# A change to a kernel

A Trainium2 kernel in Tile. Each change is traced through the code before it is run; then its result is given, and at the end why.

## The inputs

From the reference program:

~~~python
D_MODEL = 1024
BATCH = 1
SEQ = 512
DEPTH = 2
GRID_W = 64
CTX_LEN = 256
N_EVEN = (DEPTH + 1) // 2
N_ODD = DEPTH // 2
LAST_EVEN = (DEPTH - 1) - (DEPTH - 1) % 2
EPS = 1e-6
N_MOD = 9
D_FF = 2816
A_HEADS = D_MODEL // 256
A_HEAD_DIM = 64
A_V_DIM = 2 * A_HEAD_DIM
A_WIDTH = A_HEADS * A_V_DIM
Q_BLOCK = 128
ROPE_BASE = 10000.0
ROPE_FREQS = A_HEAD_DIM // 4
B_GROUPS = D_MODEL // 256
B_GROUP_CH = 128
B_WIDTH = B_GROUPS * B_GROUP_CH
B_CHUNK = 128
Q_COLS = A_HEADS * 2 * A_HEAD_DIM
K_COLS = A_HEADS * 2 * A_HEAD_DIM
V_COLS = A_HEADS * A_V_DIM
Z_COLS = 2 * B_WIDTH
IN_COLS = Q_COLS + K_COLS + V_COLS + Z_COLS
MIX_WIDTH = A_WIDTH + B_WIDTH
C_GROUPS = 4
C_GROUP_CH = D_MODEL // C_GROUPS
kernel_name = "hybrid_diffattn_gmlp_fnet_macaron_dit"
_first_inputs = setup_inputs
_narrow_inputs = setup_inputs
~~~

The reference program's inputs, by name, type and shape:

~~~text
x: float32 [1, 512, 1024]
c: float32 [1, 1024]
ctx: float32 [1, 256, 1024]
c_ctx: float32 [1024]
ada_w: float32 [2, 1024, 9216]
ada_b: float32 [2, 9216]
ffn_w_gu: float32 [2, 2, 1024, 5632]
ffn_w_down: float32 [2, 2, 2816, 1024]
mix_w_in: float32 [1, 1024, 2560]
mix_w_out: float32 [1, 1024, 1024]
diff_lambda: float32 [1, 4, 64]
diff_subln_g: float32 [1, 128]
sgu_norm_g: float32 [1, 4, 128]
sgu_norm_b: float32 [1, 4, 128]
sgu_w: float32 [1, 4, 128, 128]
sgu_b: float32 [1, 4, 128]
fourier_w_out: float32 [1, 1024, 1024]
fourier_b_out: float32 [1, 1024]
final_norm_g: float32 [1024]
~~~

## The kernel

This version passes the check below.

~~~python
from contextlib import ExitStack, contextmanager
from functools import partial
import numpy as np
import concourse.bass as bass
import concourse.tile as tile
from concourse import mybir
from concourse._compat import with_exitstack
from concourse.masks import make_identity
F32 = mybir.dt.float32
F32R = mybir.dt.float32r
BF16 = mybir.dt.bfloat16
AF = mybir.ActivationFunctionType
ALU = mybir.AluOpType
AX = mybir.AxisListType
PSUM = bass.MemoryType.PSUM
P = 128
D = 1024
KD = D // P
T = 512
TC = 256
DFF = 2816
NJ = DFF // P
NMOD = 9
EPS = 1e-6
LAM_INIT = 0.2
SLOTS, TEMPS, WEIGHTS, KEPT = 56, 7, 3, 3
TAIL_FIRST, TAIL_SPLIT = 6, 4
NORM_AT, MOD_AT = 2, 3
DOWN_AT = (0, 0, 0, 0, 3, 0)
ADA0 = dict(early=4, late=4, first_down=2, down=1, ctx=1)
ADA1 = dict(begin=2, end=20, a=2.2, b=3)
FILL = (1.3, 0.5)
EXPAND_AT = (0, 1, 2, 5)
OUT_W_AT = (2, 2, 3, 4, 5, 6, 7, 7)
@with_exitstack
def kernel_body(ctx, tc, a):
    nc = tc.nc
    cpool = ctx.enter_context(tc.tile_pool(name="cpool", bufs=1))
    spool = ctx.enter_context(tc.tile_pool(name="spool", bufs=SLOTS))
    wpool = ctx.enter_context(tc.tile_pool(name="wpool", bufs=WEIGHTS))
    pairs = ctx.enter_context(tc.tile_pool(name="pairs", bufs=2, space=PSUM))
    singles = ctx.enter_context(tc.tile_pool(name="singles", bufs=4, space=PSUM))
    tpool_ = ctx.enter_context(tc.tile_pool(name="tpool_", bufs=TEMPS))
    def slot(shape, dtype, name):
        return spool.tile(shape, dtype, tag="s", name=name)
    def temp(shape, dtype, name):
        return tpool_.tile(shape, dtype, tag="t", name=name)
    ident = cpool.tile([P, P], F32, name="ident")
    make_identity(nc, ident)
    ones_d = cpool.tile([P, P], F32, name="ones_d")
    warm = cpool.tile([P, 1], F32, name="warm")
    ones_e = cpool.tile([P, P], F32, name="ones_e")
    nc.vector.memset(ones_d, 1.0 / D)
    nc.vector.memset(ones_e, 1.0 / P)
    eps_t = cpool.tile([P, 1], F32, name="eps_t")
    nc.vector.memset(eps_t, EPS)
    eps_p = cpool.tile([P, P], F32, name="eps_p")
    nc.vector.memset(eps_p, EPS)
    NV = 2 * 72 + 8 + 8 + 1
    vecs = cpool.tile([P, NV], F32, name="vecs")
    ab = [vecs[:, l * 72:(l + 1) * 72] for l in range(2)]
    fb = vecs[:, 144:152]
    fng = vecs[:, 152:160]
    subg = vecs[:, 160:161]
    modx = [cpool.tile([P, 72], F32, name=f"modx{l}") for l in range(2)]
    modc = cpool.tile([P, 40], F32, name="modc")
    lam = cpool.tile([P, 1], F32, name="lam")
    g08 = cpool.tile([P, 1], F32, name="g08")
    mfb = cpool.tile([P, 8], F32, name="mfb")
    uid = [0]
    def nm(s):
        uid[0] += 1
        return f"{s}_{uid[0]}"
    DVE, ACT, SP = mybir.EngineType.DVE, mybir.EngineType.Activation, mybir.EngineType.SP
    def mark(*engines):
        traced = nc.cur_bb.bb.instructions
        return [next(i for i in reversed(traced) if i.engine == e) for e in engines or (DVE, ACT)]
    @contextmanager
    def behind(last):
        with ExitStack() as st:
            for i in last or ():
                st.enter_context(tc.issue_after(i))
            yield
    fill_in = []
    def bank(name):
        if fill_in:
            return fill_in[0]
        return singles.tile([P, 512], F32, tag="ps", name=nm(name))
    def banks(name):
        return pairs.tile([P, 2, 512], F32, tag="pp", name=nm(name))
    def halves(n, name):
        return [t[:, q:q + 256] for t in [bank(name) for _ in range(n // 2)] for q in (0, 256)]
    def ends(q, k, nk):
        return k == 0 and q % 2 == 0, k == nk - 1 and q % 2 == 1
    def split(src, shape, mk, name):
        hi = mk(shape, F32R, nm(name + "h"))
        lo = mk(shape, F32R, nm(name + "l"))
        nc.scalar.copy(hi, src)
        nc.vector.tensor_tensor(lo, src, hi.bitcast(F32), ALU.subtract)
        return hi, lo
    def load_w(src, shape, keep=False, pin=None):
        n = int(np.prod(shape[1:]))
        if keep:
            assert n <= 512
            raw = wpool.tile([P, 512], F32, tag="rk", name=nm("rk"), bufs=KEPT)
            wl = slot([P, 512], F32R, nm("ws"))
            wh = slot([P, 512], F32R, nm("ws"))
        else:
            wl = wpool.tile([P, 1024], F32R, tag="wl", name=nm("wl"))
            wh = wpool.tile([P, 1024], F32R, tag="wh", name=nm("wh"))
            raw = wpool.tile([P, 1024], F32, tag="raw", name=nm("raw"))
        out = []
        for t in (raw, wh, wl):
            t = t[:, :n]
            if len(shape) == 3:
                t = t.rearrange("p (k c) -> p k c", k=shape[1])
            out.append(t)
        raw, wh, wl = out
        nc.sync.dma_start(raw, src)
        nc.scalar.copy(wh, raw)
        with behind(pin):
            nc.vector.tensor_tensor(wl, raw, wh.bitcast(F32), ALU.subtract)
        return wh, wl
    def mm3(ps, w, x, first, last):
        nc.tensor.matmul(ps, w[0], x[0], start=first, stop=False)
        nc.tensor.matmul(ps, w[1], x[0], start=False, stop=False)
        nc.tensor.matmul(ps, w[0], x[1], start=False, stop=last)
    def rsqrt(v, w, eps=EPS, mk=None):
        r0 = (mk or temp)([P, w], F32, nm("r0"))
        va = temp([P, w], F32, nm("va"))
        sq = temp([P, w], F32, nm("rq"))
        nc.scalar.activation(r0, v, AF.Abs_reciprocal_sqrt, bias=eps_t)
        nc.vector.tensor_scalar(va, v, eps, None, ALU.add)
        nc.scalar.activation(sq, r0, AF.Square)
        nc.vector.scalar_tensor_tensor(sq, sq, -0.5, va, ALU.mult, ALU.mult)
        nc.vector.scalar_tensor_tensor(r0, sq, 1.5, r0, ALU.add, ALU.mult)
        return r0
    class Norm:
        def __init__(self, w):
            self.w, self.acc, self.last = w, None, None
        def add(self, x, last=False):
            sq = temp([P, self.w], F32, nm("sq"))
            nc.scalar.activation(sq, x, AF.Square)
            if self.acc is None:
                self.acc = sq
                nc.scalar.activation(warm, sq[:, 0:1], AF.Abs_reciprocal_sqrt, bias=eps_t)
            elif last:
                self.last = sq
            else:
                nc.vector.tensor_tensor(self.acc, self.acc, sq, ALU.add)
        def rstd(self, mk=None):
            ps = bank("nps")[:, :self.w]
            if self.last is not None:
                nc.tensor.matmul(ps, ones_d, self.acc, start=True, stop=False)
                nc.tensor.matmul(ps, ones_d, self.last, start=False, stop=True)
            else:
                nc.tensor.matmul(ps, ones_d, self.acc, start=True, stop=True)
            self.r = rsqrt(ps, self.w, mk=mk)
    def modulated(x, r, scale1, shift, hi, lo, w):
        t = temp([P, w], F32, nm("mt"))
        nc.vector.scalar_tensor_tensor(t, x, scale1, r, ALU.mult, ALU.mult)
        nc.scalar.activation(hi, t, AF.Identity, bias=shift)
        nc.vector.scalar_tensor_tensor(lo, t, shift, hi.bitcast(F32), ALU.add, ALU.subtract)
    class Ada:
        def __init__(self, pool, loaded=True):
            self.pool = pool
            self.cb = pool.tile([P, D], F32, tag="cb", name=nm("cb"), bufs=1)
            if loaded:
                nc.sync.dma_start(self.cb, a["cb"])
                nc.scalar.activation(self.cb, self.cb, AF.Silu)
            self.ccb = None
        def ctx(self):
            self.ccb = self.pool.tile([P, D], F32, tag="ccb", name=nm("ccb"), bufs=1)
            nc.sync.dma_start(self.ccb, a["ccb"])
            nc.scalar.activation(self.ccb, self.ccb, AF.Silu)
        def load(self, l, i):
            w = self.pool.tile([P, D], F32, tag="aw", name=nm("aw"))
            nc.sync.dma_start(w, a["adaT"][l, i])
            return w
        def dot(self, w, out, c):
            junk = self.pool.tile([P, D], BF16, tag="junk", name=nm("junk"), bufs=1)
            nc.vector.scalar_tensor_tensor(junk, w, 1.0, c, ALU.mult, ALU.mult, accum_out=out)
        def one(self, l, i, with_c=False):
            w = self.load(l, i)
            self.dot(w, modx[l][:, i:i + 1], self.cb)
            if with_c:
                self.dot(w, modc[:, i:i + 1], self.ccb)
        def fin(self, dst, l, j, k=None):
            s = slice(8 * j, 8 * j + 8) if k is None else slice(8 * j + k, 8 * j + k + 1)
            one = 1.0 if j in (1, 4, 7) else 0.0
            nc.vector.scalar_tensor_tensor(dst[:, s], dst[:, s], one, ab[l][:, s], ALU.add, ALU.add)
            if j in (2, 8):
                nc.vector.tensor_scalar(dst[:, s], dst[:, s], 0.5, None, ALU.mult)
    def col(m, j, k):
        return m[:, 8 * j + k:8 * j + k + 1]
    xs = [cpool.tile([P, T], F32, name=f"x{k}") for k in range(KD)]
    def hpair(k):
        return (slot([P, T], F32R, nm(f"hh{k}")), slot([P, T], F32R, nm(f"hl{k}")))
    def hview(h, s):
        return (h[0][:, s], h[1][:, s])
    SEG = [slice(0, 256), slice(256, 512)]
    FULL = slice(0, T)
    def residual(ps, xt, gt):
        nc.vector.scalar_tensor_tensor(xt, ps, gt, xt, ALU.mult, ALU.add)
    def down(wsrc, k0, nk, outs, hook=None):
        for m in range(KD):
            w = load_w(wsrc(m, k0, nk), [P, nk, P])
            for xt, yt, gt, wd in outs:
                ps = bank("dps")[:, :wd]
                for i in range(nk):
                    mm3(ps, (w[0][:, i], w[1][:, i]), yt(k0 + i), i == 0, i == nk - 1)
                residual(ps, xt(m), gt(m))
            if hook is not None:
                hook(m)
    def tail_w(wsrc, k0, nk):
        return [load_w(wsrc(m, k0, nk), [P, nk, P], True) for m in range(KD)]
    calls = [0]
    def down_tails(ws, k0, nk, tails, first=None):
        pending = late = None
        norm_at = DOWN_AT[calls[0]]
        calls[0] += 1
        for ti, (xt, yt, gt, wd, (each, rstd, end)) in enumerate(tails):
            if first is not None and first[ti] is not None:
                first[ti](pending[0])
                pending[1](0, TAIL_FIRST)
                late = partial(pending[1], TAIL_FIRST, KD)
                pending = None
                if len(first) > len(tails):
                    first[-1]()
            if pending is not None:
                late = partial(pending[1], TAIL_SPLIT, KD)
            for m0 in (0, 4):
                if m0 and ti == len(tails) - 1:
                    for m in range(4, KD):
                        ps = (bank("dps") if m < 6 else banks("dps")[:, 0])[:, :wd]
                        for i in range(nk):
                            mm3(ps, (ws[m][0][:, i], ws[m][1][:, i]), yt(k0 + i), i == 0, i == nk - 1)
                        residual(ps, xt(m), gt(m))
                        each(m)
                    if late is not None:
                        late()
                    break
                ps = halves(4, "dps")
                for i in range(nk):
                    for q in range(4):
                        w = ws[m0 + q]
                        mm3(ps[q], (w[0][:, i], w[1][:, i]), yt(k0 + i), *ends(q, i, nk))
                    if m0 == 0 and i == norm_at and pending is not None:
                        pending[0]()
                for q in range(4):
                    residual(ps[q], xt(m0 + q), gt(m0 + q))
                for q in range(4):
                    each(m0 + q)
                if m0 == 0 and pending is not None:
                    pending[1](0, TAIL_SPLIT)
            else:
                if late is not None:
                    late()
            pending = (rstd, end)
        return pending
    def kept(src):
        ws = [load_w(src[:, b * 4:b * 4 + 4], [P, 4, P], True) for b in range(2)]
        return lambda k: (ws[k // 4][0][:, k % 4], ws[k // 4][1][:, k % 4])
    def first_w(l, i):
        return [kept(a["wgu"][2 * l + i, j, q]) for j in range(2) for q in range(2)]
    def ffn(l, i, h, gate, tails, chunks, mid=None, ctx=None, extra=None, start=None, w1=None, ahead=None, between=None):
        li = 2 * l + i
        acts, actc = {}, {}
        def evac(g, u, wd, hi, lo):
            s = temp([P, wd], F32, nm("sil"))
            nc.scalar.activation(s, g, AF.Silu)
            p = temp([P, wd], F32, nm("prod"))
            nc.vector.tensor_tensor(p, s, u, ALU.mult)
            nc.scalar.copy(hi, p)
            nc.vector.tensor_tensor(lo, p, hi.bitcast(F32), ALU.subtract)
        def act_tiles(j):
            if j not in acts:
                acts[j] = (slot([P, T], F32R, nm("ah")), slot([P, T], F32R, nm("al")))
            return acts[j]
        def gu_x(j, w, sg, hook=None):
            wd = sg.stop - sg.start
            g = bank("g")[:, :wd]
            u = bank("u")[:, :wd]
            for o, ww in ((g, w[0]), (u, w[1])):
                for k in range(KD):
                    mm3(o, ww(k), hview(h[k], sg), k == 0, k == KD - 1)
                    if hook is not None and o is u and k == NORM_AT:
                        hook()
            hi, lo = act_tiles(j)
            evac(g, u, wd, hi[:, sg], lo[:, sg])
        pins = []
        def at_mid(mid, k):
            if k == MOD_AT:
                mid[0]()
                mid[1]()
                pins.extend(mark())
        def gu_first(nj, sg, weights, before=None, after=None):
            wd = sg.stop - sg.start
            if wd == T:
                o = [bank("gu") for _ in range(4)] + [t[:, b] for t in (banks("gu"), banks("gu")) for b in range(2)]
            else:
                o = halves(2 * nj, "gu")
            for k in range(KD):
                if before is not None:
                    before(k)
                w = weights(k)
                for i, ps in enumerate(o):
                    mm3(ps, w(i), hview(h[k], sg), *(ends(i, k, KD) if wd < T else (k == 0, k == KD - 1)))
                if after is not None:
                    after(k)
            for j in range(nj):
                hi, lo = act_tiles(j)
                evac(o[2 * j], o[2 * j + 1], wd, hi[:, sg], lo[:, sg])
        def gu_c(j, w, hook=None):
            b = bank("gc").rearrange("p (a t) -> p a t", a=2)
            for i, ww in enumerate(w):
                for k in range(KD):
                    mm3(b[:, i], ww(k), hcv(k), k == 0, k == KD - 1)
                    if hook is not None and i == 1 and k == NORM_AT:
                        hook()
            t = slot([P, 2, TC], F32R, nm("ac"))
            actc[j] = t
            evac(b[:, 0], b[:, 1], TC, t[:, 0], t[:, 1])
        def wgu(j):
            out = []
            for q in range(2):
                w = load_w(a["wgu"][li, j, q], [P, KD, P])
                out.append(lambda k, w=w: (w[0][:, k], w[1][:, k]))
            return out
        def wsrc(m, k0, nk):
            return a["wdn"][li, m][:, k0:k0 + nk]
        def hcv(k):
            return ctx["h"][k][:, 0], ctx["h"][k][:, 1]
        def yc(k):
            return actc[k][:, 0], actc[k][:, 1]
        if start is not None:
            gu_first(4, FULL, *start)
            j1 = 4
        else:
            def weights(k):
                return lambda i: w1[i](k)
            gu_first(2, SEG[0], weights, after=lambda k: at_mid(mid, k))
            gu_first(2, SEG[1], weights)
            j1 = 2
        last = len(chunks) - 1
        for ci, (c0, cn) in enumerate(chunks):
            if ci == last:
                with behind(mark(DVE, ACT, SP) if li == 0 else None):
                    ws = tail_w(wsrc, c0, cn)
            for j in range(max(j1, c0), c0 + cn):
                with behind(pins if j < 4 else None):
                    w = wgu(j)
                if j == NJ - 1:
                    if ctx is not None:
                        gu_c(j, w)
                    gu_x(j, w, SEG[0])
                    first = [None] * (len(tails) - 1) + [partial(gu_x, j, w, SEG[1])]
                    if between is not None:
                        first.append(between)
                else:
                    gu_x(j, w, FULL)
                    if ctx is not None and ci > 0:
                        gu_c(j, w)
                    first = None
                if j == NJ - 3:
                    wn = ahead()
                if extra is not None:
                    extra(j)
            if ci < last:
                outs = [(lambda m: xs[m], lambda k: acts[k], gate, T)]
                if ctx is not None and ci > 0:
                    outs.append((cx, yc, ctx["gate"], TC))
                down(wsrc, c0, cn, outs, hook=None if extra is None else lambda m: extra(ci, m))
            if ctx is not None and ci == 1:
                for b0, bn in chunks[:1]:
                    for j in range(b0, b0 + bn):
                        gu_c(j, wgu(j))
                        extra(-1)
                    down(wsrc, b0, bn, [(cx, yc, ctx["gate"], TC)])
        tl = []
        for kind, aft in tails:
            if kind == "ctx":
                tl.append((cx, yc, ctx["gate"], TC, aft))
            else:
                tl.append((lambda m, sg=kind: xs[m][:, sg], lambda k, sg=kind: hview(acts[k], sg), gate,
                           kind.stop - kind.start, aft))
        return down_tails(ws, *chunks[-1], tl, first), wn
    def next_h(l, js, segs):
        h = []
        tails = []
        for sg in segs:
            wd = sg.stop - sg.start
            n = Norm(wd)
            def each(m, n=n, sg=sg):
                n.add(xs[m][:, sg])
            def rstd(n=n):
                n.rstd()
            def end(a=0, b=KD, n=n, sg=sg, wd=wd):
                if not h:
                    h.extend(hpair(k) for k in range(KD))
                for k in range(a, b):
                    hi, lo = hview(h[k], sg)
                    modulated(xs[k][:, sg], n.r, col(modx[l], js + 1, k), col(modx[l], js, k), hi, lo, wd)
            tails.append((sg, (each, rstd, end)))
        return h, tails
    rtok = cpool.tile([P, 4, 2], F32, name="rtok")
    def fourier_h(segs):
        h = []
        tails = []
        for sg in segs:
            n = Norm(256)
            def scaled(a=0, b=KD, sg=sg):
                if not h:
                    h.extend(hpair(k) for k in range(KD))
                for k in range(a, b):
                    hi, lo = hview(h[k], sg)
                    s1 = col(modx[1], 4, k)
                    nc.scalar.activation(hi, xs[k][:, sg], AF.Copy, scale=s1)
                    nc.vector.scalar_tensor_tensor(lo, xs[k][:, sg], s1, hi.bitcast(F32), ALU.mult, ALU.subtract)
            def each(m, n=n, sg=sg, scaled=scaled):
                n.add(xs[m][:, sg])
                if sg.start:
                    scaled(m, m + 1)
            def rstd(n=n, sg=sg):
                ps = bank("nps")[:, :4]
                for i in range(2):
                    nc.tensor.matmul(ps[:, 2 * i:2 * i + 2], n.acc[:, i * P:i * P + P], ones_d[:, 0:2], start=True, stop=True)
                r = rsqrt(ps, 4)
                t0 = sg.start // P
                nc.vector.tensor_copy(rtok[:, t0:t0 + 2], r.rearrange("p (t c) -> p t c", t=2))
            def end(a=0, b=KD, sg=sg, scaled=scaled):
                if not sg.start:
                    scaled(a, b)
            tails.append((sg, (each, rstd, end)))
        return h, tails
    st0 = ExitStack()
    apool = st0.enter_context(tc.tile_pool(name="apool", bufs=2))
    crow = wpool.tile([P, D], F32, tag="raw", name="crow")[0:1]
    nc.sync.dma_start(crow, a["cb"][0:1])
    for k in range(KD):
        nc.sync.dma_start(xs[k], a["xT"][:, k])
    nc.sync.dma_start(vecs, a["vecs"])
    nc.scalar.activation(crow, crow, AF.Silu)
    ada = Ada(apool, False)
    cps = []
    for b in range(2):
        cps.append(bank("cb"))
        nc.tensor.matmul(cps[b], ones_d[0:1], crow[:, b * 512:b * 512 + 512], start=True, stop=True)
    nc.scalar.activation(warm[0:1], crow[:, 0:1], AF.Abs_reciprocal_sqrt, bias=eps_t[0:1])
    ps = bank("nps")
    sqs = []
    for k in range(KD):
        sqs.append(slot([P, T], F32, nm("sq")))
        nc.scalar.activation(sqs[k], xs[k], AF.Square)
        for o, i in ((k - 1, k),) * (k % 2) + ((k - 3, k - 1),) * (k % 4 == 3):
            nc.vector.tensor_tensor(sqs[o], sqs[o], sqs[i], ALU.add)
        if k % 4 == 3:
            nc.tensor.matmul(ps, ones_d, sqs[k - 3], start=k == 3, stop=k == 7)
    for b in range(2):
        nc.scalar.activation(ada.cb[:, b * 512:b * 512 + 512], cps[b], AF.Copy, scale=float(D))
    pins = {"sums": mark()}
    r0 = rsqrt(ps, T)
    pins["norm"] = mark()
    h = [hpair(k) for k in range(KD)]
    def start(k):
        with behind(pins["sums"] if k == 0 else pins["h"] if k == 1 else None):
            for j in (1, 0):
                ada.one(0, 8 * j + k)
                ada.fin(modx[0], 0, j, k)
        modulated(xs[k], r0, col(modx[0], 1, k), col(modx[0], 0, k), h[k][0], h[k][1], T)
        if k == 0:
            pins["h"] = mark()
    def start_w(k):
        with behind(pins["norm"] if k == 0 else pins["h"] if k < 3 else None):
            w = load_w(a["w0"][k], [P, 8, P], pin=pins["h"][:1] if k == 0 else None)
        return lambda i: (w[0][:, i], w[1][:, i])
    cxt = [slot([P, 2, TC], F32, f"cx{k}") for k in range(KD // 2)]
    def cx(m):
        return cxt[m // 2][:, m % 2]
    hc1 = []
    def ctx_h(js, norm, out, ks=range(KD)):
        for k in ks:
            t = slot([P, 2, TC], F32R, nm("hc"))
            out.append(t)
            modulated(cx(k), norm.r, col(modc, js + 1, k), col(modc, js, k), t[:, 0], t[:, 1], TC)
    def modulation(l, j, k, x=True, c=False):
        w = ada.load(l, 8 * j + k)
        for on, dst, src, layer in ((x, modx[l], ada.cb, l), (c, modc, ada.ccb, 0)):
            if on:
                ada.dot(w, dst[:, 8 * j + k:8 * j + k + 1], src)
                ada.fin(dst, layer, j, k)
    nc1 = Norm(TC)
    def ctx_load():
        with behind(mark(SP)):
            for k in range(KD // 2):
                nc.sync.dma_start(cxt[k], a["cxT"][:, 2 * k:2 * k + 2])
            ada.ctx()
    def ctx_add(k):
        for q in range(2):
            nc1.add(cx(2 * k + q))
    def modulations(js, c):
        return [((1 + c) * 1.1, partial(modulation, 0, j, k, c=c)) for j in js for k in range(KD)]
    jobs = [(0, ctx_load)] + modulations([2], True)
    jobs += [(0.7, partial(ctx_add, k)) for k in range(KD // 2)]
    jobs.append((1, nc1.rstd))
    for k in range(KD):
        jobs += [(1.1, partial(modulation, 0, j, k, False, True)) for j in (1, 0)]
        jobs.append((0.8, partial(ctx_h, 0, nc1, hc1, [k])))
    rest = modulations([3, 4], True) + modulations([5, 6, 7, 8], False)
    jobs += rest
    budget = [0]
    def some(us):
        budget[0] += us
        while jobs and budget[0] >= jobs[0][0]:
            c, f = jobs.pop(0)
            budget[0] -= c
            with behind(mark(DVE, ACT, SP) if len(jobs) < len(rest) or not rest else None):
                f()
    def extra0(j, m=None):
        if j == 7 and m is None and len(jobs) > 90:
            while jobs[0][0] > 1.5 or not jobs[0][0]:
                jobs.pop(0)[1]()
        if m is None:
            some(ADA0["ctx"] if j < 0 else ADA0["early"] if j < 8 else ADA0["late"])
        else:
            some(ADA0["first_down"] if j == 0 else ADA0["down"])
        if j == 0 and m == KD - 1:
            while len(jobs) > len(rest):
                jobs.pop(0)[1]()
            budget[0] = 0
    h2, tails = next_h(0, 3, SEG)
    hc2 = []
    nctx = Norm(TC)
    tails.insert(0, ("ctx", (lambda m: nctx.add(cx(m)), lambda: nctx.rstd(slot), lambda a=0, b=KD: None)))
    srcs = [a["wk"][0], a["wq"][0], a["wu"][0], a["wu"][1]]
    ws = []
    def mix_w(n):
        while len(ws) < n:
            ws.append(kept(srcs[len(ws)]))
    mid, _ = ffn(0, 0, h, lambda m: col(modx[0], 2, m), tails, [(0, 8), (8, 5), (13, 5), (18, 4)],
              ctx={"h": hc1, "gate": lambda m: col(modc, 2, m)}, extra=extra0, start=(start_w, start), ahead=lambda: None,
              between=lambda: mix_w(4))
    some(999)
    st0.close()
    stq = ExitStack()
    qpool = stq.enter_context(tc.tile_pool(name="qpool", bufs=4))
    st1 = ExitStack()
    gpool = st1.enter_context(tc.tile_pool(name="gpool", bufs=1))
    lt = gpool.tile([P, 2, 64], F32, name="lt")
    ls = gpool.tile([P, 2], F32, name="ls")
    lamv = gpool.tile([P, 256], F32, name="lamv")
    nc.sync.dma_start(lamv, a["lam"])
    lv = lamv.rearrange("p (a b d) -> p a b d", a=2, b=2)
    nc.vector.tensor_tensor(lt, lv[:, :, 0], lv[:, :, 1], ALU.mult)
    nc.vector.tensor_reduce(ls, lt, AX.X, ALU.add)
    nc.scalar.activation(ls, ls, AF.Exp)
    nc.vector.tensor_tensor(lam, ls[:, 1:2], ls[:, 0:1], ALU.subtract)
    nc.vector.tensor_scalar(lam, lam, -LAM_INIT, None, ALU.add)
    nc.vector.tensor_scalar(g08, subg, 1.0 - LAM_INIT, None, ALU.mult)
    def token_major(wname, outs_x, outs_c, c0, pin=None, pre=(), hook=None):
        for kp in range(KD // 2):
            if kp < len(pre):
                w = pre[kp]
            else:
                with behind(pin):
                    w = load_w(a[wname][:, 2 * kp:2 * kp + 2, c0:c0 + 512], [P, 2, 512])
            for q in range(2):
                k = 2 * kp + q
                st = [(o, (h2[k][0][:, t * P:t * P + P], h2[k][1][:, t * P:t * P + P]))
                      for t, o in enumerate(outs_x)]
                st += [(o, (hc2[k][:, 0, t * P:t * P + P], hc2[k][:, 1, t * P:t * P + P]))
                       for t, o in enumerate(outs_c)]
                for o, s in st:
                    nc.tensor.matmul(o, s[0], w[0][:, q], start=k == 0, stop=False)
                    nc.tensor.matmul(o, s[0], w[1][:, q], start=False, stop=False)
                    nc.tensor.matmul(o, s[1], w[0][:, q], start=False, stop=k == KD - 1)
            if hook is not None:
                hook(kp)
    def rotated(f, later=False):
        sw = temp([P, T], F32, nm("qs"))
        for b in range(0, P, 64):
            nc.sync.dma_start(sw[b:b + 32], f[b + 32:b + 64])
            nc.sync.dma_start(sw[b + 32:b + 64], f[b:b + 32])
        nc.vector.tensor_tensor(f, f, rc, ALU.mult)
        nc.vector.tensor_tensor(sw, sw, rsn, ALU.mult)
        nc.vector.tensor_tensor(f, f, sw, ALU.add)
        if later:
            return f
        return split(f, [P, T], slot, "rot")
    def proj(w, x, width):
        ps = bank("pj")[:, :width]
        for k in range(KD):
            mm3(ps, w(k), x(k), k == 0, k == KD - 1)
        return ps
    def weights(src):
        w = load_w(src, [P, KD, P])
        return lambda k: (w[0][:, k], w[1][:, k])
    def ctx_keys(w):
        ctx_evac(proj(w, lambda k: (hc2[k][:, 0], hc2[k][:, 1]), TC))
    def ctx_evac(ps):
        if len(kc) % 2 == 0:
            kraw.append(slot([P, 2, TC], F32, nm("kraw")))
        nc.scalar.copy(kraw[-1][:, len(kc) % 2], ps)
        kc.append(None)
        if len(kc) % 2 == 0:
            kc[-1] = kc[-2] = split(kraw[-1], [P, 2, TC], slot, "kc") if len(kc) == 2 else kraw[-1]
    def key_evac(f, ps):
        nc.scalar.copy(f, ps)
    def query_evac(f, ps):
        nc.scalar.activation(f, ps, AF.Copy, scale=64 ** -0.5)
    def gelu_evac(f, ps):
        nc.scalar.activation(f, ps, AF.Gelu_apprx_tanh)
    qf, kf, kc, kraw = [], [], [], []
    mix_w(4)
    rc = gpool.tile([P, T], F32, name="rope_c")
    rsn = gpool.tile([P, T], F32, name="rope_s")
    nc.sync.dma_start(rc, a["rope_c"])
    nc.sync.dma_start(rsn, a["rope_s"])
    fs = [slot([P, T], F32, nm("qf")) for _ in ws]
    for si, sg in enumerate(SEG):
        o = halves(4, "pj")
        for k in range(KD):
            for q in range(4):
                mm3(o[q], ws[q](k), hview(h2[k], sg), *ends(q, k, KD))
            if si == 0 and k == 2:
                mid[0]()
                mid[1]()
                pin1 = mark()
        for f, ps, ev in zip(fs, o, (key_evac, query_evac, gelu_evac, gelu_evac)):
            ev(f[:, sg], ps)
    ctx_h(3, nctx, hc2)
    kf.append(rotated(fs[0]))
    qf.append(rotated(fs[1]))
    ut = fs[2:]
    ctx_keys(ws[0])
    ng = gpool.tile([P, 512], F32, name="ng")
    nb = gpool.tile([P, 512], F32, name="nb")
    nc.sync.dma_start(ng, a["sgu_g"])
    nc.sync.dma_start(nb, a["sgu_b"])
    sgub = slot([P, 4, P], F32, "sgub")
    nc.sync.dma_start(sgub, a["sgu_bias"].rearrange("p (g c) -> p g c", g=4))
    pv = [bank("vg") for _ in range(4)]
    token_major("wg", pv, [], 0, pin1)
    stats = gpool.tile([P, 16, 6], F32, name="stats")
    mv = gpool.tile([P, 16, 2], F32, name="mv")
    vgs = []
    for t in range(4):
        v = slot([P, 512], F32, nm("vg"))
        nc.scalar.activation(v, pv[t], AF.Gelu_apprx_tanh)
        vgs.append(v)
        for g in range(4):
            nc.vector.bn_stats(stats[:, 4 * t + g], v[:, g * P:g * P + P])
            nc.vector.bn_aggr(mv[:, 4 * t + g], stats[:, 4 * t + g])
    for g in range(2, 4):
        ps = proj(weights(a["wu"][g]), lambda k: h2[k], T)
        ut.append(slot([P, T], F32, f"ut{g}"))
        gelu_evac(ut[g], ps)
    rs = rsqrt(mv[:, :, 1], 16)
    vg = []
    for t in range(4):
        for g in range(4):
            i = 4 * t + g
            nc.vector.tensor_scalar(vgs[t][:, g * P:g * P + P], vgs[t][:, g * P:g * P + P],
                                    mv[:, i, 0:1], rs[:, i:i + 1], ALU.subtract, ALU.mult)
        nc.vector.tensor_tensor(vgs[t], vgs[t], ng, ALU.mult)
        nc.vector.tensor_tensor(vgs[t], vgs[t], nb, ALU.add)
        vg.append(split(vgs[t], [P, 512], slot, "vg"))
    yb = []
    def mixing():
        wsg = load_w(a["sgu_w"], [P, 4, P])
        for g in range(4):
            ps = bank("mx").rearrange("p (n c) -> p n c", n=4)
            s = slice(g * P, g * P + P)
            for n in range(4):
                nc.tensor.matmul(ps[:, n], vg[n][0][:, s], wsg[0][:, g], start=True, stop=False)
                nc.tensor.matmul(ps[:, n], vg[n][0][:, s], wsg[1][:, g], start=False, stop=False)
                nc.tensor.matmul(ps[:, n], vg[n][1][:, s], wsg[0][:, g], start=False, stop=True)
            y = slot([P, 4, P], F32, nm("yg"))
            nc.vector.tensor_tensor(y, ps, sgub[:, g].unsqueeze(1).to_broadcast([P, 4, P]), ALU.add)
            yv = y.rearrange("p n c -> p (n c)")
            nc.vector.tensor_tensor(yv, yv, ut[g], ALU.mult)
            yb.append(split(yv, [P, T], slot, "yb"))
    for hd in range(1, 4):
        w = weights(a["wk"][hd])
        f = (slot if hd > 1 else temp)([P, T], F32, nm("kf"))
        key_evac(f, proj(w, lambda k: h2[k], T))
        kf.append(rotated(f, hd > 1))
        ctx_keys(w)
        f = (slot if hd > 1 else temp)([P, T], F32, nm("qf"))
        query_evac(f, proj(weights(a["wq"][hd]), lambda k: h2[k], T))
        qf.append(rotated(f, hd > 1))
        if hd == 2:
            mixing()
    wv = [load_w(a["wv"][:, 2 * kp:2 * kp + 2], [P, 2, 512]) for kp in range(2)]
    queues = [nc.gpsimd, nc.sync]
    def rows(dst, b, src, m):
        queues.append(queues.pop(0))
        queues[1].dma_start(dst[64 * b:64 * b + 64].bitcast(F32), src[64 * m:64 * m + 64].bitcast(F32))
    qs, ks = [], []
    def expand(hd):
        q2, k2 = [], []
        if hd > 1:
            kf[hd] = split(kf[hd], [P, T], slot, "rot")
        if hd == 2:
            kc[2] = kc[3] = split(kc[2], [P, 2, TC], slot, "kc")
        if hd > 1:
            qf[hd] = split(qf[hd], [P, T], slot, "rot")
        c = [slot([P, 2, TC], F32R, nm("c2")) for _ in range(2)]
        for i in range(2):
            for m in range(2):
                for b in range(2):
                    rows(c[i][:, m], b, kc[hd][i][:, hd % 2], m)
        for m in range(2):
            k = [slot([P, T], F32R, nm("k2")) for _ in range(2)]
            for i in range(2):
                for b in range(2):
                    rows(k[i], b, kf[hd][i], m)
            k2.append((k, (c[0][:, m], c[1][:, m])))
        for m in range(2):
            q = qpool.tile([P, T], F32R, tag="q", name=nm("q2"))
            for b in range(2):
                rows(q, b, qf[hd][b], m)
            q2.append(q)
        qs.append(q2)
        ks.append(k2)
    def expansions(kp):
        if kp < 2:
            expand(kp)
    v3 = banks("v")
    pvx = [bank("v") for _ in range(4)] + [v3[:, 0], v3[:, 1]]
    token_major("wv", pvx[:4], pvx[4:], 0, pre=wv, hook=expansions)
    vt = [slot([P, 512], F32, nm("v")) for _ in pvx]
    for i, (t, p) in enumerate(zip(vt, pvx)):
        (nc.vector.tensor_copy if i % 2 else nc.scalar.copy)(t, p)
    st1.close()
    st2 = ExitStack()
    tpool = st2.enter_context(tc.tile_pool(name="tpool", bufs=2))
    o = bank("o")
    tps = [bank("tp").rearrange("p (k c) -> p k c", k=4) for _ in range(2)]
    fill_in.append(bank("fill"))
    ya = []
    e2 = []
    wtail = []
    def wo(m):
        return load_w(a["wo"][m][:, 0:4], [P, 4, P])
    def filler():
        w = wo(0)
        for m in range(KD):
            wn = wo(m + 1) if m + 1 < KD else None
            ps = bank("fl")
            for k in range(4):
                mm3(ps, (w[0][:, k], w[1][:, k]), yb[k], k == 0, k == 3)
                yield 0.65
            residual(ps, xs[m], col(modx[0], 5, m))
            for i in range(KD):
                if OUT_W_AT[i] == m:
                    with behind(mark()):
                        wtail.append(load_w(a["wo"][i][:, 4:8], [P, 4, P], True))
            yield -1
            w = wn
    todo = filler()
    debt = [0.0]
    def fill(us):
        debt[0] += us
        while debt[0] > 0:
            t = next(todo, None)
            if t is None or t < 0:
                return t is not None
            debt[0] -= t
    class Step:
        def __init__(self, hd, qt):
            self.hd, self.qt = hd, qt
        def scores(self):
            hd, cols = self.hd, slice(self.qt * P, self.qt * P + P)
            self.mx = [tpool.tile([P, 1], F32, tag=f"mx{m}", name=nm("mx")) for m in range(2)]
            self.sm = tpool.tile([P, 2], F32, tag="sm", name=nm("sm"))
            self.p = []
            sc = []
            for m in range(2):
                t = banks("sc").rearrange("p b n -> p (b n)")[:, :768]
                q = qs[hd][m][:, cols]
                kx, kctx = ks[hd][m]
                for i in range(2):
                    nc.tensor.matmul(t[:, 0:512], q, kx[i], start=i == 0, stop=i == 1)
                    nc.tensor.matmul(t[:, 512:768], q, kctx[i], start=i == 0, stop=i == 1)
                sc.append(t)
            for m in range(2):
                nc.vector.tensor_reduce(self.mx[m], sc[m], AX.X, ALU.max, negate=True)
            for m in range(2):
                p = tpool.tile([P, 768], F32, tag=f"p{m}", name=nm("p"), bufs=2)
                nc.scalar.activation(p, sc[m], AF.Exp, bias=self.mx[m],
                                     accum_out=self.sm[:, m:m + 1])
                self.p.append(p)
            sm = self.sm
            self.c = tpool.tile([P, 2], F32, tag="c", name=nm("c"))
            nc.vector.reciprocal(self.c[:, 0:1], sm[:, 1:2])
            nc.vector.scalar_tensor_tensor(self.c[:, 0:1], self.c[:, 0:1], sm[:, 0:1], lam, ALU.mult, ALU.mult)
            nc.vector.tensor_tensor(self.c[:, 1:2], sm[:, 0:1], sm[:, 0:1], ALU.mult)
            if self.qt == 0:
                e2.append(temp([P, 4, P], F32, nm("e2")))
            self.e2 = e2[-1]
            nc.scalar.activation(self.e2[:, self.qt], eps_p, AF.Copy, scale=self.c[:, 1:2])
        def difference(self):
            p = self.p
            nc.vector.scalar_tensor_tensor(p[0], p[1], self.c[:, 0:1], p[0], ALU.mult, ALU.add)
        def transposed(self, at, b, nk):
            tp = tps[b // 4]
            c = self.qt % 2 * P
            for kk in range(nk):
                nc.tensor.transpose(tp[:, kk], self.p[0][:, (b + kk) * P:(b + kk + 1) * P], ident)
            for i in range(0, nk, 2):
                if b == 0:
                    nc.scalar.copy(at[(b + i) // 2][:, :, c:c + P], tp[:, i:i + 2])
                else:
                    nc.vector.tensor_copy(at[(b + i) // 2][:, :, c:c + P], tp[:, i:i + 2])
    def head_norm(o, hd):
        sq = temp([P, T], F32, nm("osq"))
        nc.scalar.activation(sq, o, AF.Square)
        n = tps[1].rearrange("p k c -> p (k c)")
        nc.tensor.matmul(n, ones_e, sq, start=True, stop=False)
        for qt in range(4):
            nc.tensor.matmul(n[:, qt * P:qt * P + P], e2[hd][:, qt], ident, start=False, stop=qt == 3)
        r = temp([P, T], F32, nm("hr"))
        nc.scalar.activation(r, n, AF.Ln)
        nc.scalar.activation(r, r, AF.Exp, scale=-0.5)
        y = temp([P, T], F32, nm("ya"))
        va = temp([P, T], F32, nm("hv"))
        nc.scalar.activation(va, n, AF.Copy, scale=-0.5)
        nc.scalar.activation(sq, r, AF.Square)
        nc.vector.tensor_tensor(va, va, sq, ALU.mult)
        nc.vector.scalar_tensor_tensor(y, o, g08, r, ALU.mult, ALU.mult)
        nc.vector.scalar_tensor_tensor(y, va, 1.5, y, ALU.add, ALU.mult)
        ya.append(split(y, [P, T], slot, "ya"))
    steps = [Step(hd, qt) for hd in range(4) for qt in range(4)]
    tc.keep_in_program_order(nc.scalar.preload_act_table_set("natural_log_exp_and_others"))
    at = None
    def values(hd, half):
        es = slice(hd * P, hd * P + P)
        oh = o[:, half * 256:half * 256 + 256]
        for kk in range(6):
            nc.tensor.matmul(oh, vt[kk][:, es], at[kk // 2][:, kk % 2], start=kk == 0, stop=kk == 5)
        if half == 1:
            head_norm(o, hd)
    for s in range(len(steps) + 2):
        if s < len(steps):
            steps[s].scores()
            for hd in range(2, 4):
                if s == EXPAND_AT[hd]:
                    expand(hd)
        if 0 < s <= len(steps):
            steps[s - 1].difference()
        if s % 2 == 1 and s > 2:
            values((s - 3) // 4, (s - 3) % 4 // 2)
            fill(FILL[1])
        else:
            fill(FILL[0])
        if 0 < s <= len(steps):
            prev = steps[s - 1]
            if s % 2 == 1:
                at = [slot([P, 2, 256], F32, nm("at")) for _ in range(3)]
            prev.transposed(at, 0, 4)
            prev.transposed(at, 4, 2)
    while fill(1000):
        pass
    fill_in.clear()
    st2.close()
    stq.close()
    st3 = ExitStack()
    apool = st3.enter_context(tc.tile_pool(name="apool1", bufs=2))
    ymix = yb + ya
    h3, tails = next_h(0, 6, SEG)
    def out_src(wname):
        return lambda m, k0, nk: a[wname][m][:, k0:k0 + nk]
    def out_tails(ws, ys, gate, tails):
        tl = [(lambda m, sg=sg: xs[m][:, sg], lambda k, sg=sg: hview(ys[k], sg), gate, sg.stop - sg.start, aft)
              for sg, aft in tails]
        return down_tails(ws, 4, 4, tl)
    w1 = first_w(0, 1)
    mid = out_tails(wtail, ymix, lambda m: col(modx[0], 5, m), tails)
    chunks = [(0, 6), (6, 6), (12, 6), (18, 4)]
    jobs.extend((1.1, partial(modulation, 1, j, k)) for j in range(NMOD) for k in range(KD))
    budget[0] = 0
    h4, tails = next_h(1, 0, SEG)
    rest = []
    def extra1(j, m=None):
        nonlocal ada
        if j == ADA1["begin"] and m is None:
            with behind(mark()):
                ada = Ada(apool)
        elif m is None and ADA1["begin"] < j < ADA1["end"]:
            some(ADA1["a"])
    def extra2(j, m=None):
        if m is None and j < ADA1["end"]:
            some(ADA1["b"])
    mid, w1 = ffn(0, 1, h3, lambda m: col(modx[0], 8, m), tails, chunks, mid=mid, w1=w1,
                  ahead=lambda: first_w(1, 0), extra=extra1)
    def dft_tables():
        return load_w(a["dft_c"], [P, 512], True), [load_w(a["dft_t"][:, t], [P, 512], True) for t in range(4)]
    h5, tails = fourier_h(SEG)
    mid, (tc_, tt) = ffn(1, 0, h4, lambda m: col(modx[1], 2, m), tails, chunks, mid=mid, w1=w1, ahead=dft_tables, extra=extra2)
    some(999)
    st3.close()
    st4 = ExitStack()
    fpool = st4.enter_context(tc.tile_pool(name="fpool", bufs=1))
    dc = fpool.tile([P, KD], F32, name="dc")
    ds = fpool.tile([P, 4], F32, name="ds")
    dcs = fpool.tile([P, 4, 2], F32, name="dcs")
    dch, dcl = (fpool.tile([P, KD], F32R, name=n) for n in ("dch", "dcl"))
    dsh, dsl = (fpool.tile([P, 4], F32R, name=n) for n in ("dsh", "dsl"))
    alt = fpool.tile([P, 2], F32R, name="alt")
    def constant():
        nc.vector.memset(alt.bitcast(F32), 0.0)
        nc.vector.memset(dcs, 0.0)
        nc.vector.tensor_scalar(dc, modx[1][:, 24:32], float(T) ** 0.5, None, ALU.mult)
        nc.vector.tensor_tensor(ds, dc[:, 0::2], dc[:, 1::2], ALU.add)
        for src, hi, lo in ((dc, dch, dcl), (ds, dsh, dsl)):
            nc.vector.tensor_copy(hi, src)
            nc.vector.tensor_tensor(lo, src, hi.bitcast(F32), ALU.subtract)
        nc.vector.tensor_copy(alt[:, 0:1], tc_[0][:, 128:129].bitcast(F32))
        ps = bank("dc")[:, :4]
        for kt in range(2):
            cs = slice(256 * kt, 256 * kt + P)
            mm3(ps, (tc_[0][:, cs], tc_[1][:, cs]), (dch[:, kt::2], dcl[:, kt::2]), kt == 0, kt == 1)
        nc.vector.tensor_copy(dcs[:, :, 0], ps)
    gh = [[None] * 4 for _ in range(4)]
    ny = fpool.tile([P, 4, 2, 4], F32R, name="ny")
    for t0, g in [(t0, g) for t0 in (0, 2) for g in range(4)]:
        if 2 * t0 + g in (4, 5):
            ps = banks("G")[:, :, :256]
        else:
            ps = bank("G").rearrange("p (t c) -> p t c", t=2)
        for t in range(2):
            ts_ = slice((t0 + t) * P, (t0 + t) * P + P)
            for kt in range(2):
                hk = h5[2 * g + kt]
                cs = slice(256 * kt, 256 * kt + 256)
                nc.tensor.matmul(ps[:, t], hk[0][:, ts_], tc_[0][:, cs], start=kt == 0, stop=False)
                nc.tensor.matmul(ps[:, t], hk[0][:, ts_], tc_[1][:, cs], start=False, stop=False)
                nc.tensor.matmul(ps[:, t], hk[1][:, ts_], tc_[0][:, cs], start=False, stop=kt == 1)
        pair = [slot([P, 2, 256], F32R, nm("gt")) for _ in range(2)]
        for t in range(2):
            rt = rtok[:, t0 + t, 0:1]
            nc.scalar.activation(pair[0][:, t], ps[:, t], AF.Copy, scale=rt)
            nc.vector.scalar_tensor_tensor(pair[1][:, t], ps[:, t], rt, pair[0][:, t].bitcast(F32),
                                           ALU.mult, ALU.subtract)
            gh[t0 + t][g] = (pair[0][:, t], pair[1][:, t])
        for q in range(2):
            nc.vector.tensor_copy(ny[:, t0:t0 + 2, q, g], pair[q][:, :, 128].bitcast(F32))
        if t0 == 0 and g == 0:
            constant()
            mid[0]()
            mid[1]()
    COS, SIN = slice(0, 258), slice(256, 512)
    pn = bank("pn")[0:4, :258]
    for t in range(4):
        mm3(pn, (ny[:, t, 0], ny[:, t, 1]), (tt[t][0][:, COS], tt[t][1][:, COS]), t == 0, t == 3)
        if t == 0:
            for d in (dsh, dsl):
                nc.tensor.matmul(pn[:, 0:2], d, alt, start=False, stop=False)
    fn = fpool.tile([4, 512], F32, name="fn")
    nc.vector.tensor_copy(fn[:, 0:257], pn[:, 0:257])
    nc.vector.tensor_copy(fn[:, 511:256:-1], pn[:, 1:256])
    fnh = fpool.tile([4, 512], F32R, name="fnh")
    fnl = fpool.tile([4, 512], F32R, name="fnl")
    nc.scalar.copy(fnh, fn)
    nc.vector.tensor_tensor(fnl, fn, fnh.bitcast(F32), ALU.subtract)
    for k in range(KD):
        nc.vector.tensor_tensor(mfb[:, k:k + 1], col(modx[1], 5, k), fb[:, k:k + 1], ALU.mult)
    yf = []
    for g in range(4):
        e = bank("E")
        od = bank("O")
        for dst, c0, cols in ((e[:, :258], 0, COS), (od[:, :256], 128, SIN)):
            for t in range(4):
                mm3(dst, (gh[t][g][0][:, c0:c0 + P], gh[t][g][1][:, c0:c0 + P]),
                    (tt[t][0][:, cols], tt[t][1][:, cols]), t == 0, t == 3)
        ob = temp([P, 256], F32, nm("ob"))
        nc.scalar.copy(ob, od[:, :256])
        nc.vector.memset(ob[0:1], 0.0)
        for tl, (f, r) in enumerate(((ALU.subtract, ALU.add), (ALU.add, ALU.subtract))):
            y = slot([P, T], F32, nm("yf"))
            nc.vector.tensor_tensor(y[:, 0:257:256], e[:, 0:257:256], dcs[:, g], ALU.add)
            nc.vector.tensor_tensor(y[:, 1:256], e[:, 1:256], ob[:, 1:256], f)
            nc.vector.tensor_tensor(y[:, 511:256:-1], e[:, 1:256], ob[:, 1:256], r)
            hi, lo = split(y, [P, T], slot, "yf")
            if tl == 1:
                nc.sync.dma_start(hi[0:1].bitcast(F32), fnh[g:g + 1].bitcast(F32))
                nc.sync.dma_start(lo[0:1].bitcast(F32), fnl[g:g + 1].bitcast(F32))
            yf.append((hi, lo))
    ws = tail_w(out_src("wf"), 4, 4)
    h6, tails = next_h(1, 6, SEG)
    down(lambda m, k0, nk: a["wf"][m][:, k0:k0 + nk], 0, 4,
         [(lambda m: xs[m], lambda k: yf[k], lambda m: col(modx[1], 5, m), T)],
         hook=lambda m: nc.scalar.activation(xs[m], xs[m], AF.Identity, bias=mfb[:, m:m + 1]))
    w1 = first_w(1, 1)
    mid = out_tails(ws, yf, lambda m: col(modx[1], 5, m), tails)
    tails = []
    for sg in SEG:
        n = Norm(256)
        def each(m, n=n, sg=sg):
            n.add(xs[m][:, sg], m == KD - 1 and sg.stop == T)
        def end(a0=0, b0=KD, n=n, sg=sg):
            ot = []
            for k in range(a0, b0, 2):
                t = slot([P, 2, 256], F32, nm("out"))
                for q in range(2):
                    nc.scalar.activation(t[:, q], xs[k + q][:, sg], AF.Copy, scale=fng[:, k + q:k + q + 1])
                ot.append(t)
            for i, t in enumerate(ot):
                for q in range(2):
                    nc.vector.tensor_tensor(t[:, q], t[:, q], n.r, ALU.mult)
                k = a0 + 2 * i
                if i == 0 and a0 == 0 and sg.stop == T:
                    for q in range(2):
                        nc.sync.dma_start(a["out"][:, k + q, sg], t[:, q])
                else:
                    nc.sync.dma_start(a["out"][:, k:k + 2, sg], t)
        tails.append((sg, (each, n.rstd, end)))
    last = ffn(1, 1, h6, lambda m: col(modx[1], 8, m), tails, chunks, mid=mid, w1=w1, ahead=lambda: None)[0]
    last[0]()
    last[1]()
    st4.close()
def _tables():
    t = np.arange(T)
    inv = (np.float32(10000.0) ** (-np.arange(16, dtype=np.float32) / np.float32(16))).astype(np.float32)
    ang = np.stack([(t // 64)[:, None] * inv, (t % 64)[:, None] * inv], axis=1).astype(np.float32)
    c, s = np.cos(ang), np.sin(ang)
    rc = np.zeros((2, 2, 2, 16, T), np.float32)
    rs = np.zeros((2, 2, 2, 16, T), np.float32)
    for ax in range(2):
        for hf in range(2):
            rc[:, hf, ax] = c[:, ax].T
            rs[:, hf, ax] = s[:, ax].T * (-1 if hf == 0 else 1)
    ch = np.arange(256)
    dc = np.zeros((256, 256))
    dc[:, 0:128] = np.cos(2 * np.pi * (np.outer(ch, np.arange(128)) % 256) / 256)
    dc[:, 128] = np.cos(np.pi * (ch % 2))
    dc[:, 129:256] = np.sin(2 * np.pi * (np.outer(ch, np.arange(1, 128)) % 256) / 256)
    dc /= 16.0
    ph = 2 * np.pi * (np.outer(t, np.arange(257)) % T) / T
    dt = np.concatenate([np.cos(ph), np.sin(ph[:, 1:256])], axis=1) / np.sqrt(float(T))
    return {
        "rope_c": rc.reshape(P, T), "rope_s": rs.reshape(P, T),
        "dft_c": np.ascontiguousarray(dc.astype(np.float32).reshape(2, P, 256).transpose(1, 0, 2).reshape(P, 512)),
        "dft_t": np.ascontiguousarray(dt.astype(np.float32).reshape(4, P, T).transpose(1, 0, 2)),
    }
def _layout(x, c, ctx, c_ctx, ada_w, ada_b, ffn_w_gu, ffn_w_down, mix_w_in, mix_w_out, diff_lambda,
            diff_subln_g, sgu_norm_g, sgu_norm_b, sgu_w, sgu_b, fourier_w_out, fourier_b_out, final_norm_g):
    ct = np.ascontiguousarray
    def rows(w):
        return w.reshape(-1, P, w.shape[-1]).transpose(1, 0, 2)
    def tiles(w):
        k, m = w.shape
        return w.reshape(k // P, P, m // P, P).transpose(2, 1, 0, 3)
    def wide(v):
        return np.broadcast_to(v.reshape(1, -1), (P, v.size))
    o = {}
    o["xT"] = rows(x[0].T)
    o["cxT"] = rows(ctx[0].T)
    o["cb"] = wide(c[0])
    o["ccb"] = wide(c_ctx)
    o["adaT"] = ada_w.transpose(0, 2, 1).reshape(2, 72, P, D)
    o["vecs"] = np.concatenate(
        [ada_b[0].reshape(72, P).T, ada_b[1].reshape(72, P).T, fourier_b_out[0].reshape(8, P).T,
         final_norm_g.reshape(8, P).T, diff_subln_g[0].reshape(1, P).T], axis=1)
    o["lam"] = wide(diff_lambda[0])
    gu = ffn_w_gu.reshape(4, KD, P, 2, NJ, P)
    o["wgu"] = gu.transpose(0, 4, 3, 2, 1, 5)
    o["w0"] = gu[0][:, :, :, :4].transpose(0, 1, 3, 2, 4).reshape(KD, P, 8, P)
    dn = ffn_w_down.reshape(4, NJ, P, KD, P)
    o["wdn"] = dn.transpose(0, 3, 2, 1, 4)
    w = mix_w_in[0]
    def halves(w):
        return w.reshape(D, 8, 2, 2, 16).transpose(0, 1, 3, 2, 4).reshape(D, 512)
    o["wq"] = tiles(halves(w[:, 0:512]))
    o["wk"] = tiles(halves(w[:, 512:1024]))
    o["wv"] = rows(w[:, 1024:1536])
    o["wu"] = tiles(w[:, 1536:2048])
    o["wg"] = rows(w[:, 2048:2560])
    mo = mix_w_out[0]
    o["wo"] = tiles(np.concatenate([mo[512:], mo[:512]], axis=0))
    perm = []
    for g in range(4):
        perm += [256 * g + i for i in range(128)]
        perm += [256 * g + 128] + [256 * g + 256 - i for i in range(1, 128)]
    o["wf"] = tiles(fourier_w_out[0][perm])
    o["sgu_w"] = sgu_w[0].transpose(2, 0, 1)
    o["sgu_g"] = wide(sgu_norm_g[0])
    o["sgu_b"] = wide(sgu_norm_b[0])
    o["sgu_bias"] = wide(sgu_b[0])
    return {k: ct(v) for k, v in o.items()}
def kernel(**inputs):
    import concourse.bacc as _bacc
    import concourse.tile as _tile
    from concourse.bass_utils import run_bass_kernel_spmd as _run
    nc = _bacc.Bacc("TRN2", target_bir_lowering=False, num_devices=1)
    arrays = _layout(**{k: np.asarray(v) for k, v in inputs.items()})
    arrays.update(_tables())
    aps = {}
    for name, v in arrays.items():
        aps[name] = nc.dram_tensor(f"in_{name}", v.shape, mybir.dt.from_np(v.dtype), kind="ExternalInput").ap()
    aps["out"] = nc.dram_tensor("out_dram", (P, KD, T), F32, kind="ExternalOutput").ap()
    with _tile.TileContext(nc) as tc:
        kernel_body(tc, aps)
    r = _run(nc, [{f"in_{k}": v for k, v in arrays.items()}], core_ids=[0])
    got = r.results[0]["out_dram"]
    return np.ascontiguousarray(got.transpose(2, 1, 0).reshape(1, T, D))
~~~

## The check

Each version is built for the chip and then run in the instruction-level simulator with its race detector on. The run must end, and the outputs must be finite and agree with the reference within bounds. A version can fail by a data race, a semaphore race, a deadlock, NaN or inf, wrong values, a read of memory that it has not written, or a refusal by the build. The simulator fills memory that was never written with NaN and refuses most reads of bytes that still belong to an earlier tile. Tile gives a tile its slot at its first write; tiles of one tag take their slots in the order in which the code first writes them, while other ready work may be reordered; a deadlock over slots is found when the kernel is built. The race detector takes semaphore waits and drains, with what follows from them, as order. Queue order serves between TensorE's matmuls and transposes, except in the row-tile case below; on another engine it does not order a compute instruction's write after an earlier compute instruction's read, whatever the distance. It also counts as data races, when nothing orders them, two engines on one PSUM bank and 32-partition quadrant, reads included; two matmuls from different row tiles of one tiling mode into one bank and quadrant; and two Pool instructions in which different Q7 cores both read or both write the same 16 partitions, the cores being counted from each operand's start partition. A wait on an engine's compute instruction covers its earlier compute instructions. Most reads of SBUF or PSUM bytes last written under another tensor's name are refused, padding included.

## Change 1, to the kernel above

~~~diff
--- before.py
+++ after.py
@@ -23,7 +23,7 @@
 NMOD = 9
 EPS = 1e-6
 LAM_INIT = 0.2
-SLOTS, TEMPS, WEIGHTS, KEPT = 56, 7, 3, 3
+SLOTS, TEMPS, WEIGHTS, KEPT = 56, 6, 3, 3
 TAIL_FIRST, TAIL_SPLIT = 6, 4
 NORM_AT, MOD_AT = 2, 3
 DOWN_AT = (0, 0, 0, 0, 3, 0)
~~~

### Trace

1. One hunk: the unpacking line sets `TEMPS` to 6 instead of 7. The only user is `tile_pool(name="tpool_", bufs=TEMPS)`, tag "t", handed out by `temp`. `SLOTS`, `WEIGHTS`, `KEPT`, the PSUM pools, shapes and indices keep their values. The widest temp is 512 fp32, 2 KiB per partition, so SBUF use falls by 2 KiB.

2. Question: does any stretch need a seventh live temp before one of six can be released? First stretch: opening norm. `r0 = rsqrt(ps, T)` writes r0, va and rq. va and rq end with the two `scalar_tensor_tensor` lines; r0 stays to k=7 of `start`, beside one `mt` per `modulated`. The `sqs` tiles come from `slot`. Peak 3. Then four `evac` calls use sil and prod each. That closes well below six.

3. Jobs in the first ffn: `nc1.acc` stays live over four `ctx_add` jobs, beside one sq at a time: 2. `nc1.rstd` reads acc by matmul, then writes r0, va, rq: 4 at most. `nc1.r` then lives through eight `ctx_h` jobs with mt: 2. `extra0` drains these jobs at j=0, m=7, so the norm does not reach the tails.

4. `down_tails`, ctx first: `nctx.acc` plus sq. At ti=1 `pending[0]()` makes r0 with `mk=slot`, so only va and rq are temps; then the SEG0 acc and sq arrive. At ti=2 `first[2]` is `gu_x` with rstd as hook: acc0, r0, va, rq (4), then sil and prod after the rsqrt writes. Even with all six held at once they fit, and acc0 ends at the matmul before r0 can be written. `pending[1](0, TAIL_FIRST)` adds mt beside r0. Then SEG1's acc and sq join r0 until `late()`: r0, acc, sq, mt, 4.

5. Later ffns: `gu_first` with `at_mid` runs `mid[0]` and `mid[1]` at k=3: acc, r0, va, rq, then r0 with mt, before any evac. For `out_tails` there is no `first`; at m0=0 the previous rstd gives acc, r0, va, rq and then the new acc and sq. That counts 6 with nothing released, and the older acc is already free after the matmul.

6. Mixer: `rotated` uses sw, and f is a temp only for hd=1; each is split into slots or added before the next. hd above 1 keeps f in `slot`. `rs` of the gate norm is held with va and rq, then released by the `tensor_scalar` loop before hd=1. Peak 3.

7. Attention is the long-lived case. `e2.append(temp(...))` runs at s=0, 4, 8, 12. `values` calls `head_norm` when half is 1: s=5, 9, 13, 17. At s=5, e2[0] and e2[1] are live. `head_norm` writes sq, r, y-related tiles in the order sq, r, va, y. That makes 2+4 = 6. Does one more temp fall inside? `split(y, [P, T], slot, "ya")` takes slots; `fill`, `residual`, `expand` and `load_w` take no temp. So the sum is exactly 6.

8. Tighter look at that sum: r is first written by `activation(r, n, AF.Ln)`, which needs n, hence the four matmuls that read e2[0]. e2[0] is therefore releasable before r needs a slot, so real need is at most 5. At s=8 e2[2] needs one slot; sq, r, va and y end with earlier instructions of `head_norm(o, 0)`, none of which reads e2[2]. s=9 and 13 repeat it; at s=17 only e2[3] is left. No cycle closes here.

9. Can `behind` edges make a cycle with a slot wait? `mark` picks instructions already traced, so every edge points back in program order, as do the slot waits counted above. The answer is no.

10. Fourier and end: `rstd` in `fourier_h` holds acc and three small temps; during the G loop only SEG1's acc and the temps of its `rstd` are held, as `pair` uses `slot`. `ob` is one temp per group. The final norm holds acc and last (2), then r0, va, rq after the `ones_d` matmuls: 5 even with no release. `ot` tiles are slots.

11. Contents: every temp is written in full before its reads, and `warm` takes its own tile. Reuse adds only release waits, and no value or rounding depends on which slot is taken.

12. Weighing: the riskiest place is `head_norm` at s=5, 9 and 13 with two e2 tiles and four scratch tiles, closed by its count of six and by the e2 matmuls preceding the `AF.Ln` write. Nothing reaches seven. The forecast is that the build finds no deadlock and the outputs stay the same, with at most lost overlap.

Verdict before the run: it passes the check (chance of passing: 94 in 100).

### Result

The version passed the check.

## Why change 1 passed

A near version deadlocked:

~~~text
DeadlockException: Deadlock detected!
Tile raw_2044_11443 (needed by I-11444, InstDMACopy from kernel.py::119) is waiting for a slot of tag 'raw' of pool 'wpool' (bufs=3); all of that tag's slots are held by raw_2025_11357, raw_2028_11363, raw_2041_11437.
[cut]
~~~

From that version to this one:

~~~diff
--- before.py
+++ after.py
@@ -24,5 +24,5 @@
 EPS = 1e-6
 LAM_INIT = 0.2
-SLOTS, TEMPS, WEIGHTS, KEPT = 55, 7, 3, 3
+SLOTS, TEMPS, WEIGHTS, KEPT = 56, 6, 3, 3
 TAIL_FIRST, TAIL_SPLIT = 6, 4
 NORM_AT, MOD_AT = 2, 3
~~~

Dropping `TEMPS` to 6 leaves enough temps. The tightest stretch is `head_norm`. At s=5, 9 and 13 two e2 tiles are alive, and sq, r, va and y follow. That is six if nothing is freed. The matmuls on `e2[hd][:, qt]` finish before `nc.scalar.activation(r, n, AF.Ln)` can write r, so the older e2 tile is already releasable and the real need is at most five. Norm handovers are similar: the matmul reading `self.acc` precedes the write of r0.

The near version had `55, 7`; this one has `56, 6`. It held one more temp and still deadlocked, and removing a temp cannot add a slot. What cures it is the 56th buffer of `tile_pool(name="spool", bufs=SLOTS)`. The message names only the symptom: a `raw` tile of `wpool` waiting while three others are held. Likely those weights' consumers stood behind work that lacked a slot of tag "s"; the cut message does not name that pair. The deciding rule, that a tag needs a free buffer at each first write, comes from the checker's description of slots and from the message. Which statement needs the 56th slot is not shown by any run.

On a chip. No chip run of this version is shown, and a pass in the simulator leaves that open.

The trace in hindsight. The forecast was right. Steps 7 and 8 decided it: the count of two e2 tiles plus four scratch tiles, and the release of the older e2 before the `AF.Ln` write, both recount correctly. Step 5 stops its no-release count at six, before the mt of `pending[1](0, TAIL_SPLIT)`; the early release of acc that it cites keeps the real count below that. Step 6 leaves out the `mid[0]()` call inside the mixer's first projections, which needs r0, va and rq after acc is free. The result settles the doubts in steps 8 and 9 about a slot cycle. The trace did not need to look at the tag "s" count, since `SLOTS` stayed at 56.

To carry over. When a pool's `bufs` is lowered, count the live tiles of that tag at its longest-lived users, and check whether a data dependency frees one before the next first write. Where a deadlock names one tag, compare the constants that differ, since the shortage may be in another pool.
